# A change to a kernel

A Trainium2 kernel in raw Bass. Each change is traced through the code before it is run; then its result is given, and at the end why.

## The inputs

From the reference program:

~~~python
D_MODEL = 1024
BATCH = 1
SEQ = 1024
DEPTH = 2
GRID_W = 64
CTX_LEN = 256
MIX_WIDTH = D_MODEL
F_GROUPS = 4
F_CH = MIX_WIDTH // 2 // F_GROUPS
F_WIDTH = F_GROUPS * F_CH
H_DIFF = 4
DH = MIX_WIDTH // 2 // H_DIFF // 2
DV = 2 * DH
QK_WIDTH = H_DIFF * 2 * DH
ATT_WIDTH = H_DIFF * DV
F0 = 0
Q0 = F0 + F_WIDTH
K0 = Q0 + QK_WIDTH
V0 = K0 + QK_WIDTH
G0 = V0 + ATT_WIDTH
EVEN_IN = G0 + MIX_WIDTH
CONV_WIDTH = MIX_WIDTH
CONV_K = 3
ODD_IN = 4 * CONV_WIDTH
N_EVEN = (DEPTH + 1) // 2
N_ODD = DEPTH // 2
ROPE_BASE = 10000.0
Q_BLOCK = 128
EPS = 1e-6
ATTN_SCALE = DH ** -0.5
DEPTH_2 = 1
D_RG = D_MODEL
RG_BLOCK_W = 256
RG_BLOCKS = D_RG // RG_BLOCK_W
CONV_W = 4
RG_C = 8.0
HG_EXPAND = 128
HG_HEADS = D_MODEL // HG_EXPAND
HG_DK = HG_EXPAND
HG_DV = D_MODEL // HG_HEADS
HG_CHUNK = 32
F_MIN = 1e-30
D_FF = 4 * D_MODEL
NORM_EPS = 1e-6
SPLIT_SIZES = (D_RG, D_RG, HG_HEADS * HG_DK, HG_HEADS * HG_DK, HG_HEADS * HG_DV, HG_HEADS * HG_DV, D_MODEL, D_MODEL)
def setup_inputs(seed=0):
    out = dict(first_inputs(seed))
    for name, value in second_inputs(seed + 1).items():
        if name != "x":
            out[name + "_2"] = value
    return out
def setup_inputs(seed=0):
    import zlib
    import numpy as np
    out = dict(_drawn_inputs(seed))
    spreads = {}
    factors = {'even_q_norm': 8.0,
     'even_k_norm': 8.0,
     'even_lambda_q1': 8.0,
     'even_lambda_q2': 3.228,
     'even_subln': 6.681,
     'norm_mix_2': 7.257,
     'b_r_2': 45.131,
     'b_i_2': 35.306,
     'hg_norm_2': 24.88,
     'norm_mlp_2': 18.59,
     'norm_final_2': 7.419,
     'conv_b_2': 6.322}
    for name, (base, spread) in spreads.items():
        noise = np.random.default_rng([zlib.crc32(name.encode()), seed]).standard_normal(out[name].shape)
        drawn = base * np.exp(spread * noise) if base else spread * noise
        out[name] = __import__('jax').numpy.asarray(drawn.astype(out[name].dtype))
    for name, factor in factors.items():
        out[name] = (out[name] * factor).astype(out[name].dtype)
    return out
~~~

## The kernel

This version passes the check below. Parts that the changes do not touch are left out, as marked.

~~~python
import concourse.bass as bass
from concourse import mybir
import numpy as np
F32 = mybir.dt.float32
F32R = mybir.dt.float32r
I32 = mybir.dt.int32
ALU = mybir.AluOpType
ACT = mybir.ActivationFunctionType
AX = mybir.AxisListType
P = 128
D = 1024
N = 1024
NC = 256
NK = NC + N
KT = D // P
NT = N // P
GRID_W = 64
GROUPS = 4
HEADS = 4
DH = 64
# ... lines 21 to 82 left out
def build(nc, I, out_dram):
    names = {}
    def sem(name):
        if name not in names:
            names[name] = nc.alloc_semaphore(name)
        return names[name]
# ... lines 89 to 124 left out
    X = at("X", x0, [KT, N])
# ... lines 126 to 152 left out
    qT = at("qT", x0, [HEADS, N])
    kT = at("kT", x0 + 16 * KB, [HEADS, NK])
# ... lines 155 to 166 left out
    kl = at("kl", x0 + 16 * KB, [HEADS, NK], F32R)
    obig = at("obig", x0 + 56 * KB, [32, 2 * DH])
# ... lines 169 to 173 left out
    osq = at("osq", 63 * KB, [2, 2 * DH])
    acol = at("acol", x0 + 82 * KB, [3, 16])
    ocol = at("ocol", x0 + 82 * KB + 256, [96])
    osc = at("osc", t0, [2, 4, P])
    S0, S1, PT, OUT = 0, NK, 2 * NK, 3 * NK
    BLOCKS = HEADS * NT
# ... lines 180 to 182 left out
    def rows_in(b):
        return bank(4, P) if b in (BLOCKS - 3, BLOCKS - 2) else PS[:, OUT:OUT + P]
# ... lines 185 to 214 left out
    PS = nc.alloc_psum_tensor("PS", [P, 4096], F32)
    def acc(s):
        return PS[:, s * 1024:(s + 1) * 1024]
    def bank(b, n=512, off=0):
        return PS[:, b * 512 + off:b * 512 + off + n]
# ... lines 220 to 242 left out
    def sp_program(sp):
# ... lines 244 to 260 left out
        for h in range(2):
            c = slice(h * 512, h * 512 + 512)
            for j in range(4):
                sp.dma_start(X[:, 2 * j:2 * j + 2, c], xk[:, 2 * j:2 * j + 2, c]).then_inc(sem(f"x_loaded{h}{j}"), 16)
# ... lines 265 to 287 left out
                unit_at(base + n, P * (n if n < 8 else n - 6), m)
        for n in range(2):
            unit_at(BASE["eo"] + n, P * n, squares["eo"])
        sp.wait_ge(sem("s0_psum"), 3 * BLOCKS)
        sp.wait_ge(sem("s1_psum"), 3 * BLOCKS)
        for h in range(2):
            c = slice(h * 512, h * 512 + 512)
            sp.dma_start(X[:, :, c], xk[:, :, c]).then_inc(sem("x_back"), 16)
        projection_weights(BASE["eo"], squares["eo"], 2)
        units("oi", 8, [(1024, 128), (2048, 128), (3072, 128), (0, 128)], odd_in)
        projection_weights(BASE["oo"], squares["oo"])
        with sp.Fori(0, 4) as i:
            for j, off in enumerate([0, 128, 1024, 1152, None, None, 6144, 6272]):
                u = i * 8 + (BASE["rg"] + j)
                if off is None:
                    blk = sp.snap(i * 1)
                    m = (w_r, w_i)[j - 4]
                    unit_from(u, j % 2, Wraw[:, j % 2, 0:4, :].rearrange("p (k m) c -> p k (m c)", k=2),
                              m[:, bass.ds(blk, 1), :, :].rearrange("p b k m -> p (b k) m"))
                else:
                    col = sp.snap(i * 256 + off)
                    unit_from(u, j % 2, Wraw[:, j % 2, :, :], w_in2[:, :, bass.ds(col, P)])
        with sp.Fori(0, 4) as i:
            for j in range(10):
                col = sp.snap(i * 256 + ((2048, 3072, 4096, 5120, 7168)[j % 5] + 128 * (j // 5)))
                unit_from(i * 10 + (BASE["hg"] + j), j % 2, Wraw[:, j % 2, :, :], w_in2[:, :, bass.ds(col, P)])
        projection_weights(BASE["ho"], squares["ho"])
        for c in range(4):
            for j in range(8):
                unit_at(BASE["mlp"] + 16 * c + j, c * 1024 + j * P, w_up)
            if c < 3:
                for j in range(8):
                    unit_at(BASE["mlp"] + 16 * c + 8 + j, j * P, w_down[:, c, :, :])
        projection_weights(DOWN, w_down[:, 3, :, :])
        ok = out_dram.rearrange("p (k n) -> p k n", k=KT)
        for h in range(2):
            c = slice(h * 512, h * 512 + 512)
            for j in range(4):
                sp.wait_ge(sem("out_ready"), 8 * h + 2 * j + 2)
                sp.dma_start(ok[:, 2 * j:2 * j + 2, c], X[:, 2 * j:2 * j + 2, c]).then_inc(sem("stored"), 16)
        sp.wait_ge(sem("stored"), 16 * 8)
    def pool_program(pool):
        def split(u, slot, tiles=KT):
            pool.wait_ge(hi_ready, u + 1)
            pool.tensor_tensor(Wlo[:, slot, 0:tiles, :], Wraw[:, slot, 0:tiles, :],
                               Whi[:, slot, 0:tiles, :].bitcast(F32), ALU.subtract).then_inc(lo_ready, 1)
        def splits(a, b):
            with pool.Fori(0, (b - a) // 2) as i:
                for s in range(2):
                    split(i * 2 + (a + s), (a + s) % 2)
        pool.sem_inc(lo_ready, 2)
        splits(0, BASE["eo"])
        split(BASE["eo"], 0)
        pool.wait_ge(sem("gate_read"), 16)
        pool.wait_ge(acc_ready, LAST_GATE + 3)
        def scores_done(b):
            pool.wait_ge(sem("s0_psum"), 3 * (b + 1))
            pool.wait_ge(sem("s1_psum"), 3 * (b + 1))
        def keys_split(h):
            scores_done(h)
            pool.tensor_copy(kh[h][:, :], kT[:, h, :])
            pool.drain()
            pool.tensor_tensor(kl[:, h, :], kT[:, h, :], kh[h][:, :].bitcast(F32), ALU.subtract).then_inc(sem("kl_ready"), 1)
        def block_query(b):
            q = qT[:, b % HEADS, (b // HEADS) * P:(b // HEADS + 1) * P]
            if b >= 6:
                scores_done(b - 2)
# ... lines 355 to 372 stand in the diff
                k = (b - 9) // 2
                if b % 2:
                    pool.tensor_copy(Hh[:, k, :], Y[:, k, :])
                    pool.drain()
                else:
                    pool.tensor_tensor(Bh[:, k, :], Y[:, k, :], Hh[:, k, :].bitcast(F32), ALU.subtract).then_inc(sem("yf_split"), 1)
        splits(BASE["eo"] + 2, BASE["rg"])
        with pool.Fori(0, 4) as i:
            for j in range(8):
                split(i * 8 + (BASE["rg"] + j), j % 2, 4 if j in (4, 5) else KT)
        splits(BASE["hg"], UNITS)
    gate = lambda l: 24 * l + 16
    COPY, IDN, SQRT, SQUARE = ACT.Copy, ACT.Identity, ACT.Sqrt, ACT.Square
    def act_program(act):
        def split(u, slot, load, tiles=KT):
            act.wait_ge(w_loaded[slot], load)
            act.wait_ge(acc_ready, u + 1)
            act.activation(Whi[:, slot, 0:tiles, :], Wraw[:, slot, 0:tiles, :], COPY).then_inc(hi_ready, 1)
        def split_next(i, n, b, tiles=KT):
            b += 1
            if b < UNITS:
                split(i * n + b, b % 2, i * (8 * n) + 16 * (b // 2 + 1), tiles)
        def projection(i, base, shift):
            def square(n):
                evacuated(act, 0, 2, base + n)
                act.wait_ge(sem("sq_added"), 13 * i + (0 if n < 2 else max(n - 2, 1)))
                k, h = (n, 0) if n < 8 else (n - 6, 1)
                if n == 0:
                    act.activation(sacc[:, :, :].rearrange("p h n -> p (h n)"), X[:, 0, :], SQUARE).then_inc(sem("sq_ready"), 1)
                elif n == 1:
                    act.activation(sqs[:, :, :].rearrange("p h n -> p (h n)"), X[:, 1, :], SQUARE).then_inc(sem("sq_ready"), 1)
                else:
                    act.activation(sqs[:, n % 2, :], X[:, k, h * 512:h * 512 + 512], SQUARE).then_inc(sem("sq_ready"), 1)
            def root(h):
                act.wait_ge(sem("ss_psum"), 2 * i + h + 1)
                act.activation(Rn[:, h, :], bank(4 + h), SQRT, bias=EPSC, scale=1.0 / D).then_inc(sem("rms_root"), 1)
            def high(h, k):
                act.wait_ge(sem("tn_ready"), 16 * i + 8 * h + k + 1)
                act.activation(((Bh, Bh, Hh)[i])[:, k, h * 512:h * 512 + 512], tn[:, k % 2, :], IDN, bias=shift(k)).then_inc(sem("norm_hi"), 1)
            for n in range(14):
                split_next(0, 2, base + n + 1)
                square(n)
                if n == 7:
                    root(0)
                if 9 <= n < 13 and i < 3:
                    high(0, 2 * (n - 9))
                    high(0, 2 * (n - 9) + 1)
            root(1)
            if i < 3:
                for k in range(KT):
                    high(1, k)
        act.wait_ge(sem("params_loaded"), 16)
        act.wait_ge(sem("eps_set"), 1)
        act.activation(cs[:, :, 0], P1[:, COL1["c"]:COL1["c"] + 8], ACT.Silu).then_inc(sem("cs_ready"), 1)
        act.activation(cs[:, :, 1], P1[:, COL1["c_ctx"]:COL1["c_ctx"] + 8], ACT.Silu).then_inc(sem("cs_ready"), 1)
        act.wait_ge(sem("lb_shifted"), 1)
        act.activation(small[:, 0:8], small[:, 0:8], ACT.Exp).then_inc(sem("lb_exp"), 1)
        act.wait_ge(sem("lam_abs"), 1)
        act.activation(small[:, 32:40], small[:, 24:32], ACT.Exp, scale=-1.0).then_inc(sem("lam_exp"), 1)
        act.wait_ge(sem("lamsum"), 1)
        act.activation(small[:, 8:10], bank(0, 2), ACT.Exp).then_inc(sem("lamexp"), 1)
        for n in range(2 * KT):
            h, k = n // KT, n % KT
            act.wait_ge(sem(f"x_loaded{h}{k // 2}"), 16)
            if n == 12:
                act.wait_ge(sem("xsq_read"), 1)
            act.activation(xsq[:, n % 12, :], X[:, k, h * 512:h * 512 + 512], SQUARE).then_inc(sem("xsq_ready"), 1)
        split(0, 0, 16)
        for h in range(2):
            act.wait_ge(sem("xsq_read"), 2 * h + 2)
            act.activation(Rx[:, h * 512:h * 512 + 512], bank(4 + h), SQRT, bias=EPSC, scale=1.0 / D).then_inc(sem("x_root"), 1)
        def rows_out(j):
            act.wait_ge(sem("ada_psum"), 2 * j + 2)
            act.activation(mrow[:, :, :], PS[:, 6 * 512:8 * 512].rearrange("p (t n) -> p t n", t=2)[:, :, 0:256], COPY).then_inc(sem("m_copied"), 1)
        def high_half(n):
            k, c = n // 2, slice(n % 2 * 512, n % 2 * 512 + 512)
            act.wait_ge(sem("x_tn"), n + 1)
            act.activation(Hh[:, k, c], tnx[:, n % 4, :], IDN, bias=M[:, k, 0:1]).then_inc(sem("x_hi"), 1)
# ... lines 451 to 461 left out
        for k in range(KT):
# ... lines 463 to 466 left out
            act.activation(xsq[:, 4 + k % 4, 0:NC], Xc[:, k, :], SQUARE).then_inc(sem("csq_ready"), 1)
        act.wait_ge(sem("x_lo"), 2 * KT)
        act.dma_start(rope[:, :, :], nW["rope"].rearrange("p (a n) -> p a n", a=2)).then_inc(sem("rope_loaded"), 16)
        def context_root():
            act.wait_ge(sem("csq_read"), KT)
            act.activation(Rc[:, :], bank(6, NC), SQRT, bias=EPSC, scale=1.0 / D).then_inc(sem("c_root"), 1)
            act.dma_start(tok[:, :, :, :, :].rearrange("p h c a n -> p (h c a n)"), nW["token_dft"]).then_inc(sem("tok_loaded"), 16)
        def context_modulate():
            for k in range(KT):
# ... lines 476 to 478 left out
                act.activation(tnc[:, k % 2, :], Xc[:, k, :], IDN, scale=A0c[:, k:k + 1], bias=M[:, k, 1:2])
# ... lines 480 to 493 left out
        def qk_square(c):
# ... lines 495 to 497 left out
            act.activation(qsq[:, 0:N], acc(u % 2), SQUARE)
            if c >= 4:
                act.activation(qsq[:, N:NK], bank(6, NC), SQUARE)
# ... lines 501 to 505 left out
            act.activation((qraw if c < 4 else kraw)[:, c % 2, 0:N], acc(u % 2), COPY).then_inc(acc_free[u % 2], 1)
        def qk_root(c):
            act.wait_ge(sem("qssq"), c + 1)
            act.wait_ge(sem("qR_free"), c + 1)
            act.activation(qR[:, 0:N], bank(4, N), SQRT, bias=EPSC, scale=1.0 / DH)
            if c >= 4:
                act.activation(qR[:, N:NK], bank(7, NC), SQRT, bias=EPSC, scale=1.0 / DH)
            act.drain().then_inc(sem("qroot"), 1)
        def v_copy(c):
            u = BASE["v"] + c
            split_next(0, 2, u)
            got(act, 0, 2, u)
            if c:
                act.wait_ge(sem("v_psum"), c)
            act.activation(qsq[:, 0:N], acc(u % 2), COPY)
            act.activation(qsq[:, N:NK], bank(6, NC), COPY)
            act.drain().then_inc(acc_free[u % 2], 1)
        split_next(0, 2, 1)
        uf_out(0)
        uf_out(1)
        context_root()
        split_next(0, 2, 2)
        fold_copy(0)
        context_modulate()
        uf_out(2)
        split_next(0, 2, 3)
        fold_copy(1)
        fourier_out(0)
        uf_out(3)
        fold_copy(2)
        fourier_out(1)
        qk_square(0)
        fold_copy(3)
        fourier_out(2)
        qk_root(0)
        qk_square(1)
        fourier_out(3)
        for c in range(1, 7):
            qk_root(c)
            qk_square(c + 1)
        qk_root(7)
        for c in range(4):
            v_copy(c)
        act.wait_ge(sem("v_psum"), 4)
        act.wait_ge(sem("qR_free"), 9)
        with act.Fori(0, 2) as i:
            for s in range(2):
                split_next(i, 2, BASE["g"] + s)
                got(act, i, 2, BASE["g"] + s)
                act.wait_ge(sem("sg_free"), i * 2 + (s + 1))
                act.activation((qsq, qR)[s][:, 0:N], acc(s), ACT.Silu).then_inc(acc_free[s], 1)
        for u in range(BASE["g"] + 4, LAST_GATE):
            split_next(0, 2, u)
            got(act, 0, 2, u)
            act.activation(Y[:, u - BASE["g"], :], acc(u % 2), ACT.Silu).then_inc(acc_free[u % 2], 1)
        split_next(0, 2, LAST_GATE)
        def exps(b):
            for m in range(2):
                act.wait_ge(sem("negmax"), 2 * b + m + 1)
                if b >= 4 and m:
                    act.wait_ge(sem("weights_ready"), b - 1)
                act.activation(weights_of(b, m)[:, :], PS[:, (S0, S1)[m]:(S0, S1)[m] + NK], ACT.Exp,
                               bias=acol[:, b % 3, 5 + m:6 + m], accum_out=acol[:, b % 3, 7 + m:8 + m]).then_inc(sem("exp_ready"), 1)
        def weights_out(b):
            act.wait_ge(sem("pt_psum"), b + 1)
            if b:
                act.wait_ge(sem("o_psum"), b if b < BLOCKS - 2 else b - 1)
# ... lines 573 to 579 stand in the diff
                act.activation(Y[:, 7, :], bank(5, N), COPY).then_inc(acc_free[1], 1)
            if c == 3:
                split_next(0, 2, BASE["eo"])
            if c >= 4:
                output_out(c - 4)
            if c >= 3:
# ... lines 586 to 592 stand in the diff
            hd, c = n % HEADS, slice(n // HEADS * 512, n // HEADS * 512 + 512)
            act.wait_ge(sem("y_raw"), n + 1)
            act.activation(Hh[:, 4 + hd, c], Y[:, 4 + hd, c], COPY).then_inc(sem("y_hi"), 1)
        weights_out(29)
        output_out(28)
        act.drain()
        act.activation(Y[:, 7, :], Y[:, 7, :], ACT.Silu).then_inc(sem("g7_ready"), 1)
        weights_out(30)
        output_root(0)
        output_out(29)
        weights_out(31)
        output_out(30)
        y_high(0)
        y_high(1)
        output_out(31)
        y_high(2)
        output_root(1)
        for n in range(3, 8):
            y_high(n)
        projection(0, BASE["eo"], lambda k: M[:, 24 + k, 0:1])
        for i in range(8):
            b = BASE["oi"] + 4 * i
            if i:
                split_next(0, 2, b)
                act.wait_ge(acc_free[1], (b - 1) // 2 + 2)
                act.activation(Hh[:, i - 1, :], cv[:, :], COPY).then_inc(sem("yo_hi"), 1)
            got(act, 0, 2, b)
            split_next(0, 2, b + 1)
            act.wait_ge(sem("cgs_free"), i + 1)
            act.activation(cgs[:, :], acc(0), COPY).then_inc(acc_free[0], 1)
            split_next(0, 2, b + 2)
            got(act, 0, 2, b + 2)
            act.wait_ge(sem("osg_free"), i + 1)
            act.activation(sg[:, :], acc(0), ACT.Silu).then_inc(acc_free[0], 1)
            split_next(0, 2, b + 3)
        split_next(0, 2, BASE["oo"])
        evacuated(act, 0, 2, BASE["oo"] - 1)
        act.activation(Hh[:, 7, :], cv[:, :], COPY).then_inc(sem("yo_hi"), 1)
        projection(1, BASE["oo"], lambda k: ZERO[:, 0:1])
        for i in range(4):
            b = BASE["rg"] + 8 * i
            for m in range(2):
                if i and m == 0:
                    split_next(0, 2, b)
                got(act, 0, 2, b + m)
                split_next(0, 2, b + m + 1)
                act.wait_ge(sem("xp_free"), i * 2 + (m + 1))
                act.activation(xp[:, 3:3 + N], acc(m), COPY).then_inc(acc_free[m], 1)
                act.wait_ge(sem("xc_ready"), i * 2 + (m + 1))
                act.activation(xch[:, m, :], xc[:, m, :], COPY).then_inc(sem("xch_ready"), 1)
            for m in range(2):
                if m:
                    split_next(0, 2, b + 3, 4)
                got(act, 0, 2, b + 2 + m)
                act.wait_ge(sem("scan_done"), i * 2 + (m + 1))
                act.activation(gel[:, m, :], acc(m), ACT.Gelu_apprx_tanh).then_inc(acc_free[m], 1)
            split_next(0, 2, b + 4, 4)
            got(act, 0, 2, b + 4)
            act.activation(ra[:, 1, :], bank(4, N), ACT.Sigmoid, bias=P2[:, i * 2 + COL2["b_r_2"] + 1:i * 2 + COL2["b_r_2"] + 2]).then_inc(sem("rg_psum_read"), 1)
            act.activation(ra[:, 0, :], acc(0), ACT.Sigmoid, bias=P2[:, i * 2 + COL2["b_r_2"]:i * 2 + COL2["b_r_2"] + 1]).then_inc(acc_free[0], 1)
            split_next(0, 2, b + 5)
            got(act, 0, 2, b + 5)
            act.activation(Yr[:, i * 2 + 1, :], bank(6, N), ACT.Sigmoid, bias=P2[:, i * 2 + COL2["b_i_2"] + 1:i * 2 + COL2["b_i_2"] + 2]).then_inc(sem("rg_psum_read"), 1)
            act.activation(Yr[:, i * 2, :], acc(1), ACT.Sigmoid, bias=P2[:, i * 2 + COL2["b_i_2"]:i * 2 + COL2["b_i_2"] + 1]).then_inc(acc_free[1], 1)
            split_next(0, 2, b + 6)
            for m in range(2):
                act.drain()
                act.wait_ge(sem("ru_free"), i * 2 + (m + 1))
                act.activation(ru[:, :], ra[:, m, :], ACT.Tanh, scale=NSPL[:, i * 2 + m:i * 2 + m + 1])
                act.drain()
                act.activation(ra[:, m, :], ra[:, m, :], ACT.Exp, scale=SPL[:, i * 2 + m:i * 2 + m + 1]).then_inc(sem("a_ready"), 1)
# ... lines 664 to 673 left out
        def head_norm(h):
            act.wait_ge(sem("ho_psum"), h + 1)
            act.wait_ge(sem("gm_ready"), h + 1)
            act.activation(hg[:, :], bank(6, N), SQUARE).then_inc(sem("hosq"), 1)
            act.wait_ge(sem("hossq"), h + 1)
            act.activation(hroot, hss, SQRT, bias=EPSC, scale=1.0 / P).then_inc(sem("horoot"), 1)
# ... lines 680 to 687 left out
        def f_out(h):
# ... lines 689 to 697 left out
            act.activation(hk[:, :], acc(u % 2), ACT.Sigmoid, scale=-1.0).then_inc(acc_free[u % 2], 1)
# ... lines 699 to 754 left out
    def dve_program(dve):
        stt, tt, ts = dve.scalar_tensor_tensor, dve.tensor_tensor, dve.tensor_scalar
        def projection(i, base, add_to, gain, shift):
            H, L = ((Bh, Bl), (Bh, Bl), (Hh, Hl), (None, None))[i]
            def residual(n):
                u = base + n
                got(dve, 0, 2, u)
                if n < 2:
                    add_to(X[:, n, :], acc(u % 2), n).then_inc(acc_free[u % 2], 1)
                else:
                    k, h = (n, 0) if n < 8 else (n - 6, 1)
                    add_to(X[:, k, h * 512:h * 512 + 512], acc(u % 2)[:, 0:512], k).then_inc(acc_free[u % 2], 1)
            def add_square(n):
                dve.wait_ge(sem("sq_ready"), 14 * i + n + 1)
                if n == 1:
                    tt(sacc[:, :, :], sacc[:, :, :], sqs[:, :, :], ALU.add).then_inc(sem("sq_added"), 1)
                else:
                    h = 0 if n < 8 else 1
                    tt(sacc[:, h, :], sacc[:, h, :], sqs[:, n % 2, :], ALU.add).then_inc(sem("sq_added"), 1)
# ... lines 774 to 778 left out
            def scaled(h, k):
                c = slice(h * 512, h * 512 + 512)
                if i == 3:
                    stt(X[:, k, c], X[:, k, c], gain(k), Rn[:, h, :], ALU.mult, ALU.mult).then_inc(sem("out_ready"), 1)
                else:
                    stt(tn[:, k % 2, :], X[:, k, c], gain(k), Rn[:, h, :], ALU.mult, ALU.mult).then_inc(sem("tn_ready"), 1)
            def low(h, k):
                dve.wait_ge(sem("norm_hi"), 16 * i + 8 * h + k + 1)
                c = slice(h * 512, h * 512 + 512)
                stt(L[:, k, c], tn[:, k % 2, :], shift(k), H[:, k, c].bitcast(F32), ALU.add, ALU.subtract).then_inc(sem("norm_lo"), 1)
# ... lines 789 to 837 left out
        def modulation_columns(j):
            dve.wait_ge(sem("m_psum"), j + 1)
            ps = bank(4 + j % 2, 8).rearrange("p (a b) -> p a b", b=2)
            tt(M[:, 2 * j:2 * j + 2, :], ps[:, 0:2, :], bias_of(2 * j, 2), ALU.add)
            tt(M[:, 8 + 2 * j:10 + 2 * j, :], ps[:, 2:4, :], bias_of(8 + 2 * j, 2), ALU.add)
            dve.drain()
            g = P1[:, COL1["norm_g"] + 2 * j:COL1["norm_g"] + 2 * j + 2]
            stt(A0c[:, 2 * j:2 * j + 2], M[:, 8 + 2 * j:10 + 2 * j, 1], 1.0, g, ALU.add, ALU.mult)
            stt(A0[:, 2 * j:2 * j + 2], M[:, 8 + 2 * j:10 + 2 * j, 0], 1.0, g, ALU.add, ALU.mult)
            dve.drain().then_inc(sem("m_ready"), 1)
        def scaled_half(n):
            k, c = n // 2, slice(n % 2 * 512, n % 2 * 512 + 512)
            stt(tnx[:, n % 4, :], X[:, k, c], A0[:, k:k + 1], Rx[:, c], ALU.mult, ALU.mult).then_inc(sem("x_tn"), 1)
        def low_half(n):
            k, c = n // 2, slice(n % 2 * 512, n % 2 * 512 + 512)
            dve.wait_ge(sem("x_hi"), n + 1)
            stt(Hl[:, k, c], tnx[:, n % 4, :], M[:, k, 0:1], Hh[:, k, c].bitcast(F32), ALU.add, ALU.subtract).then_inc(sem("x_lo"), 1)
        def add_fours(n):
            a = 4 * (n % 3)
            for b in (0, 2):
                dve.wait_ge(sem("xsq_ready"), 4 * n + b + 2)
                tt(xsq[:, a + b, :], xsq[:, a + b, :], xsq[:, a + b + 1, :], ALU.add)
            dve.drain()
            tt(xsq[:, a, :], xsq[:, a, :], xsq[:, a + 2, :], ALU.add).then_inc(sem("xsq_added"), 1)
# ... lines 862 to 880 left out
        ts(w, z, 2.0, None, ALU.add)
# ... lines 882 to 889 left out
        for q in (15, 13, 11, 9, 7, 5, 3):
            dve.drain()
            stt(pz, pz, 1.0 / q, s2, ALU.add, ALU.mult)
        dve.drain()
        stt(pz, pz, 1.0, w, ALU.add, ALU.mult)
# ... lines 895 to 897 left out
        stt(pz, pz, 2.0, w, ALU.mult, ALU.add)
# ... lines 899 to 911 left out
        ts(OMLB, LB, -1.0, 1.0, ALU.mult, ALU.add)
# ... lines 913 to 917 left out
        ts(NLAM, NLAM, -LAM_INIT, None, ALU.add)
# ... lines 919 to 921 left out
        dve.drain()
        for k in range(KT):
            tt(Xc[:, k, :], Xc[:, k, :], Rc[:, :], ALU.mult).then_inc(sem("c_scaled"), 1)
        for g in range(GROUPS):
            lo = bank(4, N).rearrange("p (a h c n) -> p a h c n", a=2, h=2, c=2)
            Z = Zf[:, g % 2, :, :, :, :]
            dve.wait_ge(sem("chan_psum"), g + 1)
            dve.wait_ge(sem("hi_copied"), g + 1)
            tt(fa[:, :, :, :, :], lo, Z[:, 0:2, :, :, :], ALU.add)
            tt(fb[:, :, :, :, :], lo, Z[:, 0:2, :, :, :], ALU.subtract)
            dve.drain().then_inc(sem("fold_done"), 1)
            tt(Z[:, 0, :, :, :], fa[:, 0, :, :, :], fa[:, 1, :, :, :], ALU.add)
            tt(Z[:, 2, :, :, :], fa[:, 0, :, :, :], fa[:, 1, :, :, :], ALU.subtract)
            tt(Z[:, 1, :, 0, :], fb[:, 0, :, 0, :], fb[:, 1, :, 1, :], ALU.subtract)
            tt(Z[:, 1, :, 1, :], fb[:, 0, :, 1, :], fb[:, 1, :, 0, :], ALU.add)
            tt(Z[:, 3, :, 0, :], fb[:, 0, :, 0, :], fb[:, 1, :, 1, :], ALU.add)
            tt(Z[:, 3, :, 1, :], fb[:, 0, :, 1, :], fb[:, 1, :, 0, :], ALU.subtract)
            dve.drain().then_inc(sem("fold_ready"), 1)
            for k in range(KT if g == 0 else 0):
                dve.wait_ge(sem("c_hi"), k + 1)
                tt(Hcl[:, k, :], tnc[:, k % 2, :], Hch[:, k, :].bitcast(F32), ALU.subtract).then_inc(sem("c_lo"), 1)
        dve.wait_ge(sem("chan_psum"), GROUPS)
        dve.memset(vrow[:, :], 0.0).then_inc(sem("vrow_cleared"), 1)
        dve.wait_ge(sem("rope_loaded"), 16)
        for c in range(8):
            ph, n, dst, off = ("q", N, qT, 0) if c < 4 else ("k", NK, kT, NC)
            g = QG if ph == "q" else P1[:, COL1["even_k_norm"]:COL1["even_k_norm"] + 1]
            s, hd = c % 2, c % 4
            dve.wait_ge(sem("qroot"), c + 1)
            dve.wait_ge(acc_free[s], (BASE[ph] + hd) // 2 + 2)
            dve.reciprocal(qR[:, 0:n], qR[:, 0:n])
            dve.drain()
            stt(qz[:, :], (qraw if ph == "q" else kraw)[:, s, 0:N], g, qR[:, 0:N], ALU.mult, ALU.mult)
            if ph == "k":
                stt(kT[:, hd, 0:NC], kraw[:, s, N:NK], g, qR[:, N:NK], ALU.mult, ALU.mult)
            dve.drain().then_inc(sem("qR_free"), 1)
            dve.stream_shuffle(qzs[:, :], qz[:, :], SWAP16)
            dve.drain()
            tt(qz[:, :], qz[:, :], rope[:, 0, :], ALU.mult)
            tt(qzs[:, :], qzs[:, :], rope[:, 1, :], ALU.mult)
            dve.drain()
            tt(dst[:, hd, off:off + N], qz[:, :], qzs[:, :], ALU.add)
            dve.drain()
        with dve.Fori(0, 2) as i:
            for s in range(2):
                h = dve.snap(i * 256 + s * 128)
                dve.wait_ge(sem("v_psum"), i * 2 + (s + 1))
                dve.tensor_copy(vT[:, 2:10, bass.ds(h, P)], bank(4, N).rearrange("p (t v) -> p t v", v=P))
                dve.tensor_copy(vT[:, 0:2, bass.ds(h, P)], bank(7, 2 * P).rearrange("p (t v) -> p t v", v=P))
                dve.drain().then_inc(sem("v_out"), 1)
        def gate_row(t):
            dve.wait_ge(sem("gate_psum"), t + 1)
            dve.tensor_copy(vrow[:, :], bank(4 + t % 2, 256)).then_inc(sem("gate_copied"), 1)
        def gate_column(t):
            dve.wait_ge(sem("gate_turned"), t + 1)
            tt(M[:, 16 + 2 * t:18 + 2 * t, :], bank(6 + t % 2, 4).rearrange("p (a b) -> p a b", b=2), bias_of(16 + 2 * t, 2), ALU.add).then_inc(sem("gate_done"), 1)
        products_after = {0: 0, 3: 1, 5: 2, 8: 3}
        for t in range(16):
            if t:
                gate_column(t - 1)
            gate_row(t)
            if t in products_after:
                u = products_after[t]
                evacuated(dve, 0, 2, BASE["g"] + u)
                tt(Y[:, u, :], Y[:, u, :], (qsq, qR)[u % 2][:, 0:N], ALU.mult).then_inc(sem("sg_free"), 1)
        gate_column(15)
        dve.drain()
# ... lines 989 to 1002 stand in the diff
        def combine(b):
            s = b % 3
            dve.wait_ge(sem("exp_ready"), 2 * b + 2)
            if b >= 3:
                dve.wait_ge(sem("o_ready"), b - 2)
            dve.reciprocal(acol[:, s, 9:11], acol[:, s, 7:9])
            dve.drain()
# ... lines 1010 to 1025 stand in the diff
            dve.drain()
        def rows_scaled(n):
            h, hd = n // HEADS, n % HEADS
            if n >= 2:
                dve.wait_ge(sem("oT_psum"), n - 1)
            tt(osc[:, n % 2, :, :], obig[:, 16 * h:16 * h + 16, :].rearrange("p (t a) v -> p t a v", a=HEADS)[:, :, hd, :],
               ocol[:, 64 + 16 * h:80 + 16 * h].rearrange("p (t a) -> p t a", a=HEADS)[:, :, hd:hd + 1].to_broadcast([P, 4, P]),
               ALU.mult).then_inc(sem("osc_ready"), 1)
        def y_of(n):
            return Y[:, 4 + n % HEADS, n // HEADS * 512:n // HEADS * 512 + 512]
        def gated_rows(n):
            dve.wait_ge(sem("oT_psum"), n + 1)
            stt(y_of(n), bank((5, 6, 4)[n % 3]), SUBG, y_of(n), ALU.mult, ALU.mult).then_inc(sem("y_raw"), 1)
        def rows_low(n):
            dve.wait_ge(sem("y_hi"), n + 1)
            hd, c = n % HEADS, slice(n // HEADS * 512, n // HEADS * 512 + 512)
            tt(Hl[:, 4 + hd, c], y_of(n), Hh[:, 4 + hd, c].bitcast(F32), ALU.subtract).then_inc(sem("y_lo"), 1)
# ... lines 1043 to 1057 stand in the diff
        rows_low(1)
        rows_inverse(1)
        rows_scaled(4)
        rows_scaled(5)
        rows_low(2)
        rows_low(3)
        gated_rows(4)
        rows_scaled(6)
        gated_rows(5)
        rows_scaled(7)
        gated_rows(6)
        gated_rows(7)
        for n in range(4, 8):
            rows_low(n)
        dve.wait_ge(sem("x_back"), 32)
        def gated(layer):
            return lambda x, ps, k: stt(x, ps, M[:, gate(layer) + k, 0:1], x, ALU.mult, ALU.add)
        def plain(x, ps, k):
            return tt(x, x, ps, ALU.add)
        projection(0, BASE["eo"], gated(0), lambda k: A1[:, k:k + 1], lambda k: M[:, 24 + k, 0:1])
        dve.memset(up[:, :], 0.0)
        cw = COL1["odd_conv_w"]
        dve.drain()
        for i in range(8):
            b = BASE["oi"] + 4 * i
            w = [P1[:, cw + 8 * t + i:cw + 8 * t + i + 1] for t in range(3)]
            evacuated(dve, 0, 2, b)
            got(dve, 0, 2, b + 1)
            tt(up[:, 1:1 + N], acc(1), cgs[:, :], ALU.mult).then_inc(acc_free[1], 1)
            dve.drain().then_inc(sem("cgs_free"), 1)
            ts(cv[:, :], up[:, 0:N], w[0], None, ALU.mult)
            dve.drain()
            stt(cv[:, :], up[:, 1:1 + N], w[1], cv[:, :], ALU.mult, ALU.add)
            dve.drain()
            stt(cv[:, :], up[:, 2:2 + N], w[2], cv[:, :], ALU.mult, ALU.add)
            dve.drain()
            evacuated(dve, 0, 2, b + 2)
            tt(cv[:, :], cv[:, :], sg[:, :], ALU.mult)
            dve.drain().then_inc(sem("osg_free"), 1)
            got(dve, 0, 2, b + 3)
            tt(cv[:, :], cv[:, :], acc(1), ALU.mult).then_inc(acc_free[1], 1)
            dve.wait_ge(sem("yo_hi"), i + 1)
            dve.drain()
            tt(Hl[:, i, :], cv[:, :], Hh[:, i, :].bitcast(F32), ALU.subtract).then_inc(sem("yo_lo"), 1)
            dve.drain()
        projection(1, BASE["oo"], gated(1), lambda k: P1[:, COL1["norm_mix_2"] + k:COL1["norm_mix_2"] + k + 1], lambda k: ZERO[:, 0:1])
        dve.memset(xp[:, :], 0.0)
        dve.drain().then_inc(sem("xp_free"), 1)
        for i in range(4):
            b = BASE["rg"] + 8 * i
            for m in range(2):
                w = [P2[:, i * 2 + COL2["conv_w_2"] + 8 * t + m:i * 2 + COL2["conv_w_2"] + 8 * t + m + 1] for t in range(4)]
                cb = P2[:, i * 2 + COL2["conv_b_2"] + m:i * 2 + COL2["conv_b_2"] + m + 1]
                evacuated(dve, 0, 2, b + m)
                ts(xc[:, m, :], xp[:, 3:3 + N], w[3], cb, ALU.mult, ALU.add)
                for t in (2, 1, 0):
                    dve.drain()
                    ins = stt(xc[:, m, :], xp[:, t:t + N], w[t], xc[:, m, :], ALU.mult, ALU.add)
                ins.then_inc(sem("xc_ready"), 1)
                if m == 0:
                    dve.drain().then_inc(sem("xp_free"), 1)
                dve.wait_ge(sem("xch_ready"), i * 2 + (m + 1))
                tt(xcl[:, m, :], xc[:, m, :], xch[:, m, :].bitcast(F32), ALU.subtract).then_inc(sem("xcl_ready"), 1)
            for m in range(2):
                dve.drain()
                evacuated(dve, 0, 2, b + 5)
                yf = Yr[:, i * 2 + m, :]
# ... lines 1125 to 1129 left out
                stt(tmp, tmp, 1.0, ru[:, :], ALU.add, ALU.mult).then_inc(sem("w_ready"), 1)
# ... lines 1131 to 1133 left out
                dve.tensor_tensor_scan(tmp, ra[:, m, :], yf, 0.0, ALU.mult, ALU.add)
# ... lines 1135 to 1165 left out
        def states(h):
            dve.wait_ge(sem("kv_psum"), h + 1)
            for c in range(1, 8):
# ... lines 1169 to 1171 left out
                else:
                    stt(hS[:, c - 1, :], hS[:, c - 2, :], hdec[:, c - 1:c], kv, ALU.mult, ALU.add)
                dve.drain()
            dve.drain().then_inc(sem("states_ready"), 1)
        def row_sums(h):
            dve.wait_ge(sem("hosq"), h + 1)
            dve.tensor_reduce(hss, hg[:, :].rearrange("p (c v) -> p c v", v=P), AX.X, ALU.add).then_inc(sem("hossq"), 1)
# ... lines 1179 to 1184 left out
        def mix_in(h):
# ... lines 1186 to 1189 left out
            tt(Yr[:, h, :], Yr[:, h, :], hm[:, :], ALU.add)
# ... lines 1191 to 1198 left out
        for h in range(HG_HEADS):
# ... lines 1200 to 1206 left out
            ts(hF[:, :], hF[:, :], omlb, lb, ALU.mult, ALU.add)
# ... lines 1208 to 1261 left out
        for c in range(4):
# ... lines 1263 to 1270 left out
            for k in range(8 if c < 3 else 0):
                u = BASE["mlp"] + 16 * c + 8 + k
                got(dve, 0, 2, u)
                tt(X[:, k, :], X[:, k, :], acc(k % 2), ALU.add).then_inc(acc_free[k % 2], 1)
            dve.drain()
        projection(3, DOWN, plain, lambda k: P2[:, COL2["norm_final_2"] + k:COL2["norm_final_2"] + k + 1], None)
    def pe_program(pe):
# ... lines 1278 to 1483 left out
            pe.wait_ge(sem("ctx_free"), c + 1)
            context(BASE["k"] + c).then_inc(acc_ready, 1)
        for c in range(4):
            half(BASE["v"] + c, 0)
            if c == 0:
                qk_sum(7)
            else:
                if c == 1:
                    pe.wait_ge(sem("qroot"), 8)
                v_turn(c - 1)
            half(BASE["v"] + c, 1)
            if c == 0:
                pe.wait_ge(sem("ctx_free"), 5)
            context(BASE["v"] + c).then_inc(acc_ready, 1)
        half(BASE["g"], 0)
        v_turn(3)
        half(BASE["g"], 1).then_inc(acc_ready, 1)
        def gate_tiles(t):
            pe.wait_ge(sem(f"gate_loaded{t % 2}"), 16 * (t // 2 + 1))
            if t >= 2:
                pe.wait_ge(sem("gate_copied"), t - 1)
            column_tiles(bank(4 + t % 2, 256), adaV[t % 2], "gate_psum")
            pe.drain().then_inc(sem("gate_read"), 1)
        def gate_turn(t):
            pe.wait_ge(sem("gate_copied"), t + 1)
            if t >= 2:
                pe.wait_ge(sem("gate_done"), t - 1)
            for a in range(2):
                ins = mm(bank(6 + t % 2, 2, 2 * a), vrow[:, a * P:(a + 1) * P], pick[:, :], start=True, stop=True)
            ins.then_inc(sem("gate_turned"), 1)
        pe.wait_ge(sem("v_out"), 5)
        pe.wait_ge(sem("vrow_cleared"), 1)
        for t in range(2):
            mm(bank(4 + t, 256), ident, vrow[:, :], start=True, stop=True)
        gate_tiles(0)
        turns = [(0,), (1, 2), (3,), (4,), (5, 6), (7,), (8,), (9, 10), (11,), (12,), (13,), (14,)]
        for n in range(12):
            u = BASE["g"] + 1 + n // 2
            last = half(u, n % 2)
            if n % 2:
                last.then_inc(acc_ready, 1)
            for t in turns[n]:
                gate_turn(t)
                gate_tiles(t + 1)
        def late_gate(h):
            if h == 0:
                pe.wait_ge(lo_ready, LAST_GATE + 3)
                pe.wait_ge(sem("gate_done"), 15)
            c = slice(h * 512, h * 512 + 512)
            for k in range(KT):
                last = triple(LAST_GATE, k, bank(5 + h), (Hh, Hl), c)
            if h:
                last.then_inc(acc_ready, 1)
        def scores(b):
            s, h = b % 2, b % HEADS
            if b == 0:
                evacuated(pe, 0, 2, LAST_GATE - 2)
                evacuated(pe, 0, 2, LAST_GATE - 1)
            if b < HEADS:
                terms = ((qT[:, h, 0:P], kT[:, h, :]),)
            else:
                terms = ((qh[:, s, :], kh[h][:, :]), (ql[:, s, :], kh[h][:, :]), (qh[:, s, :], kl[:, h, :]))
                pe.wait_ge(sem("ql_ready"), b - HEADS + 1)
                pe.wait_ge(sem("kl_ready"), min(b - HEADS + 1, HEADS))
            if b:
                pe.wait_ge(sem("exp_ready"), 2 * b)
            end = len(terms) - 1
            for i, (k1, w1, k0, w0) in enumerate(((0, 256, 0, 512), (256, 512, 512, 512), (768, 512, 1024, 256))):
# ... lines 1552 to 1558 stand in the diff
        def turn(b):
            pe.wait_ge(sem("weights_ready"), b + 1)
            if b == 0:
                evacuated(pe, 0, 2, LAST_GATE)
            if b:
                pe.wait_ge(sem("pt_ready"), b)
            if 2 <= b < BLOCKS - 1:
                pe.wait_ge(sem("o_ready"), b - 1)
            for t in range(10):
                ins = pe.transpose(PS[:, PT + t * P:PT + (t + 1) * P], weights_of(b, 0)[:, t * P:(t + 1) * P], ident)
            ins.then_inc(sem("pt_psum"), 1)
        def output(b):
            h = b % HEADS
            pe.wait_ge(sem("pt_ready"), b + 1)
            if b == BLOCKS - 2:
                pe.wait_ge(sem("o_ready"), b)
            for t in range(10):
                ins = mm(rows_in(b), probT[:, b % 2, t, :], vT[:, t, h * P:(h + 1) * P], start=(t == 0), stop=(t == 9))
            ins.then_inc(sem("o_psum"), 1)
        def rows_turn(n):
            pe.wait_ge(sem("osc_ready"), n + 1)
            if n == 0:
                pe.wait_ge(sem("pt_ready"), BLOCKS)
            if n == 2:
                pe.wait_ge(sem("o_ready"), BLOCKS - 1)
            if n >= 3:
                pe.wait_ge(sem("y_raw"), n - 2)
            for t in range(4):
                ins = pe.transpose(bank((5, 6, 4)[n % 3], P, t * P), osc[:, n % 2, t, :], ident)
            ins.then_inc(sem("oT_psum"), 1)
        for c in range(BLOCKS):
            scores(c)
            if c == 0:
                gate_turn(15)
            if c < 2:
                late_gate(c)
            if c >= 2:
                turn(c - 2)
            if c >= 3:
                output(c - 3)
        def even_wait(h, k):
            if k < 4:
                pe.wait_ge(sem("yf_split"), k + 1)
                pe.wait_ge(sem("exp_ready"), 2 * BLOCKS)
            else:
                pe.wait_ge(sem("y_lo"), 4 * h + k - 3)
        e0, A, B = BASE["eo"], range(4), range(4, 8)
        even = (Hh, Hl, Bh)
        quad(e0, A, even, even_wait, (0,))
        turn(30)
        output(29)
        turn(31)
        output(30)
        rows_turn(0)
        rows_turn(1)
        output(31)
        rows_turn(2)
        rows_turn(3)
        quad(e0, A, even, even_wait, (1,))
        quad(e0 + 1, A, even, even_wait, (0,))
        rows_turn(4)
        rows_turn(5)
        quad(e0 + 1, A, even, even_wait, (1,))
        rows_turn(6)
        rows_turn(7)
        quad(e0, B, even, even_wait, (0,))
        quad(e0 + 1, B, even, even_wait, (0,))
# ... lines 1626 to 1817 left out
~~~

## The check

Each version is built for the chip and then run in the instruction-level simulator with its race detector on. The run must end, and the outputs must be finite and agree with the reference within bounds. A version can fail by a data race, a semaphore race, a deadlock, NaN or inf, wrong values, a read of memory that it has not written, or a refusal by the build. The simulator fills memory that was never written with NaN and refuses most reads of bytes that still belong to an earlier tile.

## Change 1, to the kernel above

~~~diff
--- before.py
+++ after.py
@@ -355,18 +355,10 @@
             pool.tensor_copy(qh[:, b % 2, :], q)
             pool.drain()
             pool.tensor_tensor(ql[:, b % 2, :], q, qh[:, b % 2, :].bitcast(F32), ALU.subtract).then_inc(sem("ql_ready"), 1)
-        def block_square(b):
-            pool.wait_ge(sem("o_ready"), b + 1)
-            if b >= 2:
-                pool.wait_ge(sem("o_summed"), b - 1)
-            pool.tensor_tensor(osq[:, b % 2, :], obig[:, b, :], obig[:, b, :], ALU.mult).then_inc(sem("osq_ready"), 1)
-        for b in range(HEADS, BLOCKS + 5):
+        for b in range(HEADS, BLOCKS):
             if b < 2 * HEADS:
                 keys_split(b - HEADS)
-            if b < BLOCKS:
-                block_query(b)
-            if b >= 5:
-                block_square(b - 5)
+            block_query(b)
             if b == 8:
                 split(BASE["eo"] + 1, 1)
             if 9 <= b < 17:
@@ -573,7 +565,9 @@
             act.activation(probT[:, b % 2, :, :].rearrange("p t n -> p (t n)"), PS[:, PT:PT + NK], COPY).then_inc(sem("pt_ready"), 1)
         def output_out(b):
             act.wait_ge(sem("o_psum"), b + 1)
-            act.activation(obig[:, b, :], rows_in(b), IDN, scale=acol[:, b % 3, 9:10]).then_inc(sem("o_ready"), 1)
+            act.activation(obig[:, b, :], rows_in(b), IDN, scale=acol[:, b % 3, 9:10])
+            act.activation(osq[:, b % 2, :], rows_in(b), SQUARE, scale=acol[:, b % 3, 9:10],
+                           accum_out=ocol[:, b:b + 1]).then_inc(sem("o_ready"), 1)
         for c in range(BLOCKS):
             if c == 2:
                 got(act, 0, 2, LAST_GATE)
@@ -586,7 +580,7 @@
                 weights_out(c - 3)
             exps(c)
         def output_root(h):
-            act.wait_ge(sem("o_summed"), 16 * h + 16)
+            act.drain()
             act.activation(ocol[:, 32 + 16 * h:48 + 16 * h], ocol[:, 16 * h:16 * h + 16], SQRT, bias=EPSC,
                            scale=1.0 / (2 * DH)).then_inc(sem("oroot"), 1)
         def y_high(n):
@@ -989,14 +983,16 @@
         stt(A1, M[:, 32:40, 0], 1.0, P1[:, COL1["norm_g"] + 8:COL1["norm_g"] + 16], ALU.add, ALU.mult)
         def shifts(b):
             s = b % 3
-            for i in range(2):
+            dve.wait_ge(sem("s1_psum"), 3 * b + 1)
+            if b == 0:
+                dve.wait_ge(sem("s0_psum"), 3)
+            dve.reduce_max(acol[:, s, 3:4], PS[:, S1:S1 + 256], AX.X).then_inc(sem("shared_read"), 1)
+            for i in range(3):
                 dve.wait_ge(sem("s0_psum"), 3 * b + i + 1)
-                dve.reduce_max(acol[:, s, i:i + 1], bank(i), AX.X)
-            dve.wait_ge(sem("s0_psum"), 3 * b + 3)
+                dve.reduce_max(acol[:, s, i:i + 1], bank(i, 512 if i < 2 else 256), AX.X)
+            dve.drain()
+            dve.tensor_reduce(acol[:, s, 5:6], acol[:, s, 0:3], AX.X, ALU.max, negate=True).then_inc(sem("negmax"), 1)
             dve.wait_ge(sem("s1_psum"), 3 * b + 3)
-            dve.reduce_max(acol[:, s, 2:4], bank(2).rearrange("p (m n) -> p m n", m=2), AX.X)
-            dve.drain()
-            dve.tensor_reduce(acol[:, s, 5:6], acol[:, s, 0:3], AX.X, ALU.max, negate=True).then_inc(sem("negmax"), 1)
             dve.reduce_max(acol[:, s, 4:5], bank(3, N), AX.X)
             dve.drain()
             dve.tensor_reduce(acol[:, s, 6:7], acol[:, s, 3:5], AX.X, ALU.max, negate=True).then_inc(sem("negmax"), 1)
@@ -1010,16 +1006,11 @@
             stt(acol[:, s, 11:12], acol[:, s, 7:8], acol[:, s, 10:11], NLAM, ALU.mult, ALU.mult)
             dve.drain()
             stt(weights_of(b, 0)[:, :], weights_of(b, 1)[:, :], acol[:, s, 11:12], weights_of(b, 0)[:, :], ALU.mult, ALU.add).then_inc(sem("weights_ready"), 1)
-        def block_sum(b):
-            dve.wait_ge(sem("osq_ready"), b + 1)
-            dve.tensor_reduce(ocol[:, b:b + 1], osq[:, b % 2, :], AX.X, ALU.add).then_inc(sem("o_summed"), 1)
         for c in range(BLOCKS + 1):
             if c < BLOCKS:
                 shifts(c)
             if c >= 1:
                 combine(c - 1)
-            if c >= 6:
-                block_sum(c - 6)
         def rows_inverse(h):
             dve.wait_ge(sem("oroot"), h + 1)
             dve.reciprocal(ocol[:, 64 + 16 * h:80 + 16 * h], ocol[:, 32 + 16 * h:48 + 16 * h])
@@ -1043,15 +1034,11 @@
         rows_inverse(0)
         rows_scaled(0)
         rows_scaled(1)
-        for b in (27, 28, 29):
-            block_sum(b)
         gated_rows(0)
         rows_scaled(2)
         gated_rows(1)
         rows_scaled(3)
-        block_sum(30)
         gated_rows(2)
-        block_sum(31)
         dve.wait_ge(sem("g7_ready"), 1)
         gated_rows(3)
         rows_low(0)
@@ -1552,7 +1539,7 @@
                 for n, (q, k) in enumerate(terms):
                     one = mm(PS[:, S1 + k1:S1 + k1 + w1], q[64:128], k[64:128, k1:k1 + w1], start=(n == 0), stop=(n == end))
                     if i == 2 and n == 0:
-                        pe.wait_ge(sem("s1_psum"), 3 * b + 1)
+                        pe.wait_ge(sem("shared_read" if b else "s1_psum"), b + 1)
                     zero = mm(PS[:, S0 + k0:S0 + k0 + w0], q[0:64], k[0:64, k0:k0 + w0], start=(n == 0), stop=(n == end))
                 one.then_inc(sem("s1_psum"), 1)
                 zero.then_inc(sem("s0_psum"), 1)
~~~

### Trace

1. Hunks in the diff's order.
- Pool: `block_square` is gone with its waits on `o_ready` and `o_summed`. The loop shrinks from `range(HEADS, BLOCKS + 5)` to `range(HEADS, BLOCKS)`.
- ACT `output_out`: a second activation reads `rows_in(b)`, writes `osq[:, b % 2, :]` and sums into `ocol[:, b:b + 1]`. `o_ready` moves to it.
- ACT `output_root`: the wait on `o_summed` becomes `act.drain()`.
- DVE `shifts`: column 3 is reduced first from `PS[:, S1:S1 + 256]`, with a new semaphore `shared_read`; columns 0 to 2 follow, then 4.
- DVE: `block_sum` and its calls go.
- PE `scores`: the mid-block wait becomes `shared_read >= b + 1`, or `s1_psum >= 1` for b = 0.

2. Bank map. S0 is columns 0 to 1279: banks 0, 1 and the lower half of 2. S1 is 1280 to 2559: the upper half of 2, then 3 and 4. PT starts at 2560 (banks 5, 6 and half of 7), and OUT is 3840 to 3967 in bank 7. In `scores`, i=0 writes bank 2 upper and bank 0; i=1 writes banks 3 and 1; i=2 writes bank 4 and bank 2 lower. The only bank shared inside a block is 2.

3. Can DVE read bank 2 upper while PE writes bank 2 lower? For b >= 1, DVE waits `s1_psum >= 3b + 1`, reads the 256 columns, then increments `shared_read` to b + 1. PE holds the i=2 `zero` until that value. In between PE writes only banks 1, 3 and 4. For b = 0, PE waits `s1_psum >= 1`, and DVE waits `s0_psum >= 3` before its first read, so bank 2 is finished. The Trainium skill's PSUM page forbids two engines in one bank and quadrant together; these waits keep them apart.

4. Does the new PE wait still cover the old one? The old wait kept the i=0 `one` (rows 64 to 127) ahead of the i=2 `zero` (rows 0 to 63) in bank 2, two row tiles. `shared_read >= b + 1` is reached only after DVE has seen `s1_psum >= 3b + 1`. The `start=True` of `zero` clears bits in bank 2, but the `one` group there has ended and is never added to again.

5. Deadlock through `shared_read`? PE stands inside `scores(b)` until DVE reaches `shifts(b)`, which comes after `combine(b-2)`. That needs `exp_ready >= 2b - 2`, while `scores(b)` already waited for 2b. From b = 5 it needs `o_ready >= b - 4`, that is `output_out(b-5)`; ACT runs this at trip c = b-1, before `exps(b-1)`, whose completion PE has seen.
- b=0: DVE may still be at `gate_column(15)`, which needs `gate_turn(15)`, issued after `scores(0)`. PE does not wait for DVE in `scores(0)`, so no cycle forms.
- b=1: `shifts(1)` precedes `combine(0)` and needs only `s1_psum >= 4`.
- b=16: `combine(14)` needs `exp_ready >= 30` and `o_ready >= 12`; PE has seen 32, after `output_out(11)`.
- b=31: `combine(29)` needs 60 and 27; PE has seen 62.

6. Reductions. The old `bank(2)` split gave the lower half to column 2 and the upper to column 3. Now `bank(2, 256)` is 1024 to 1279 into column 2, and 1280 to 1535 goes into column 3. Columns 0 to 2 are drained before the first negated reduce, column 4 before the second. `negmax` still rises twice per block. After the first, ACT reads banks 0 to 2 while DVE reads only banks 3 and 4; that keeps the two readers on different banks.

7. Early overwrite of `acol`? `shifts(b)` writes slot b % 3 after PE's increments, themselves behind `exp_ready >= 2b`, so the biases of `exps(b-3)` have been read. Column 9 is rewritten by `combine(b)` behind `o_ready >= b - 2`, now raised after both uses of the scale in `output_out(b-3)`.

8. New activation: legality and value. SQUARE reads fp32 PSUM and writes SBUF; a `[P, 1]` scale and an accumulator output are both forms ScalarE has, and `exps` already uses `accum_out`. The page's formula is `func(scale * in + bias)`, so the result is the square of the scaled row that IDN writes to `obig`. Summing 128 squares into column b matches the removed reduce. The root still scales by 1/(2·DH) = 1/128.

9. Is `rows_in(b)` overwritten between the two ACT reads? `o_ready` is on the second. `turn(b)` waits `o_ready >= b - 1` for 2 <= b < 31 before writing bank 7, and `output(b-1)` comes after it on PE. Example: at c=10, `turn(8)` waits 7, so `output_out(6)` is finished before `output(7)` writes OUT. At the tail, `turn(30)` waits 29, freeing OUT of block 28. Blocks 29 and 30 use bank 4: `output(30)` waits `o_ready >= 30`, and `rows_turn(2)` waits 31 before reusing bank 4. Block 31 uses OUT while the row turns use banks 5, 6 and 4.

10. Does `obig` lose its completion signal? The first activation carries no increment. The ScalarE queue is strict FIFO, though that alone is issue order. Its reader, `rows_scaled`, follows `rows_inverse`, which waits `oroot`; that increment follows `act.drain()`. `output_root(0)` comes after `output_out(28)`, `output_root(1)` after `output_out(31)`. The same drains stand between the `ocol` sums and the SQRT that reads them, so all sixteen columns are written.

11. `osq` now has no reader. Two blocks write one slot on ACT, but `output_out(b+2)` waits for later PE work. For instance `output_out(2)` needs `o_psum >= 3`, and PE's `turn(3)` before `output(2)` needs `o_ready >= 2`; the slot-0 write of block 0 has finished by then. The 63 KB address's other tenants are in left-out lines; no clash is shown.

12. Pool without `block_square`. Query slots are guarded by `scores_done(b - 2)`. At b=9 `Hh[:, 0, :]` is overwritten after `scores_done(7)`, which lies beyond both `late_gate` reads on PE. `yf_split` still reaches 4 at b = 10, 12, 14, 16. The later `splits` wait on `hi_ready` themselves. `Bh`'s address is in left-out lines.

13. Tail. No printed line still waits on `osq_ready` or `o_summed`. ACT's `y_high(2)` needs `gated_rows(2)`, which needs `rows_turn(2)` and `o_ready >= 31`; `output_out(30)` comes earlier on ACT. `output_root(1)` follows, and `rows_inverse(1)` waits for it. The order holds.

14. Weighing: no printed line leads to a fault. The riskiest new access is DVE's early read of bank 2 upper during `scores(b)`, closed by `pe.wait_ge(sem("shared_read" if b else "s1_psum"), b + 1)`. What remains is unseen aliasing of `osq` or `Bh`. The forecast is that the version will pass.

Verdict before the run: it passes the check (chance of passing: 87 in 100).

### Result

The version passed the check. It also gave the right result on a Trainium2 chip.

## Why change 1 passed

A near version deadlocked:

~~~text
DeadlockException: Deadlock detected!
simulate(): machine quiescent with 22 timeline(s) still parked — deadlock:
  core 0 I-1383: parked on SemWait { wait: SyncWait { sync_type: semaphore, id: 172, ant_name: Some("negmax"), wait_mode: sem_ge_imm, wait_value: Some(1), wait_reg: None }, receive_overhead_ns: 8 }
  core 0 I-263: parked on SemWait { wait: SyncWait { sync_type: semaphore, id: 128, ant_name: Some("s0_psum"), wait_mode: sem_ge_imm, wait_value: Some(96), wait_reg: None }, receive_overhead_ns: 0 }
[cut]
~~~

From that version to this one:

~~~diff
--- before.py
+++ after.py
@@ -985,4 +985,6 @@
             s = b % 3
             dve.wait_ge(sem("s1_psum"), 3 * b + 1)
+            if b == 0:
+                dve.wait_ge(sem("s0_psum"), 3)
             dve.reduce_max(acol[:, s, 3:4], PS[:, S1:S1 + 256], AX.X).then_inc(sem("shared_read"), 1)
             for i in range(3):
@@ -1538,5 +1540,5 @@
                     one = mm(PS[:, S1 + k1:S1 + k1 + w1], q[64:128], k[64:128, k1:k1 + w1], start=(n == 0), stop=(n == end))
                     if i == 2 and n == 0:
-                        pe.wait_ge(sem("shared_read"), b + 1)
+                        pe.wait_ge(sem("shared_read" if b else "s1_psum"), b + 1)
                     zero = mm(PS[:, S0 + k0:S0 + k0 + w0], q[0:64], k[0:64, k0:k0 + w0], start=(n == 0), stop=(n == end))
                 one.then_inc(sem("s1_psum"), 1)
~~~

The easiest place to break was the first block. PE runs `scores(0)` before `gate_turn(15)`, while DVE runs `gate_column(15)`, which waits `gate_turned >= 16`, before `shifts(0)`. A wait inside `scores(0)` on something that `shifts(0)` produces therefore closes a cycle.

The near version had that wait: `pe.wait_ge(sem("shared_read"), b + 1)` with no exception for b = 0. Its message shows a wait on `negmax` for 1, which is `exps(0)`, so `shifts(0)` never produced its first negated maximum. It also shows `s0_psum` for 96, which is SP's `3 * BLOCKS`. The parked PE and DVE waits are not in the uncut lines; likely they are `shared_read` for 1 and `gate_turned` for 16.

The passing line `sem("shared_read" if b else "s1_psum")` lets PE finish block 0 after its own i=0 product. That gives up the `shared_read` guard on bank 2, so `dve.wait_ge(sem("s0_psum"), 3)` holds DVE's first read until the lower half is written.

For b >= 1 the DVE work ahead of `shifts(b)` waits only for values already reached: `gate_turned` and the score counts of earlier blocks, and from b = 2 also `exp_ready` and, from b = 5, `o_ready` for `combine(b-2)`. The ordering rule comes from the code; the bank × quadrant rule comes from the PSUM skill page.

The trace in hindsight. The forecast was right. Step 5 decided it: its b=0 line names the `gate_column(15)` and `gate_turn(15)` order that stopped the near version, and step 3 gives the DVE wait on `s0_psum`.

Step 3 is false where it says "In between PE writes only banks 1, 3 and 4": the last i=0 `zero` is issued after the `one` that raises `s1_psum`, so bank 0 can still be written too. The banks are 0, 1, 3 and 4; DVE is then reading bank 2, so the conclusion stands.

Steps 11 and 12 left the other tenants of `osq`'s address and the address of `Bh` to left-out lines. The pass shows no clash in the simulator, and the chip run gave the right result.

To carry over. When a wait on one engine is moved to a signal from another engine's loop, trace the first trip against the work each engine still has queued before that loop. If the first trip is exempted, check that another wait still keeps the two engines out of the shared PSUM bank.
